# A change to a kernel

A Trainium2 kernel in raw Bass. Each change is traced through the code before it is run; then its result is given, and at the end why.

## The inputs

From the reference program:

~~~python
D_MODEL = 1024
BATCH = 1
SEQ = 256
DEPTH = 2
HEAD_DIM = 64
A_HEADS = 8
A_KV = 2
B_HEADS = 8
B_KV = 2
C_HEADS = 16
D_FF = 2816
GRID_W = 64
Q_BLOCK = 128
WINDOW = 128
NA_KH = 8
NA_KW = 16
ROPE_THETA = 10000.0
EPS = 1e-6
EVEN_IN = (A_HEADS + 2 * A_KV + B_HEADS + 2 * B_KV) * HEAD_DIM
EVEN_OUT = (A_HEADS + B_HEADS) * HEAD_DIM
ODD_IN = 3 * C_HEADS * HEAD_DIM
ODD_OUT = C_HEADS * HEAD_DIM
NEG_INF = -1e30
DEPTH_2 = 1
N_META = 16
BLK = 128
META_BLK = BLK
MLA_HEADS = 6
MLA_Q_RANK = 256
MLA_KV_RANK = 128
MLA_NOPE = 64
MLA_ROPE = 32
MLA_V = 64
DIFF_HEADS = 4
DIFF_QK = 32
DIFF_V = 2 * DIFF_QK
SWA_HEADS = 6
SWA_KV_HEADS = 2
SWA_HD = 64
REL_BUCKETS = 32
REL_MAX_DIST = 128
N_BIAS_HEADS = DIFF_HEADS + SWA_HEADS
D_FF_2 = -(-(8 * D_MODEL) // (3 * 256)) * 256
NEG_INF_2 = -1e30
D_IN = sum(IN_WIDTHS)
IN_OFFSETS = tuple(sum(IN_WIDTHS[:i + 1]) for i in range(len(IN_WIDTHS) - 1))
D_MIX = MLA_HEADS * MLA_V + DIFF_HEADS * DIFF_V + SWA_HEADS * SWA_HD
def setup_inputs(seed=0):
    out = dict(first_inputs(seed))
    for name, value in second_inputs(seed + 1).items():
        if name != "x":
            out[name + "_2"] = value
    return out
def setup_inputs(seed=0):
    import zlib
    import numpy as np
    out = dict(_drawn_inputs(seed))
    spreads = {}
    factors = {'a_q_norm': 5.744,
     'a_k_norm': 6.304,
     'b_sink': 8.0,
     'c_rel_bias': 2.761,
     'attn_norm_2': 3.943,
     'mla_q_norm_2': 8.0,
     'mla_kv_norm_2': 8.0,
     'diff_lambda_2': 64.0,
     'diff_subln_2': 39.177,
     'swa_sinks_2': 43.236,
     'ffn_norm_2': 4.041,
     'final_norm_2': 8.119}
    for name, (base, spread) in spreads.items():
        noise = np.random.default_rng([zlib.crc32(name.encode()), seed]).standard_normal(out[name].shape)
        drawn = base * np.exp(spread * noise) if base else spread * noise
        out[name] = __import__('jax').numpy.asarray(drawn.astype(out[name].dtype))
    for name, factor in factors.items():
        out[name] = (out[name] * factor).astype(out[name].dtype)
    return out
~~~

## The kernel

This version passes the check below. Parts that the changes do not touch are left out, as marked.

~~~python
import math
from contextlib import ExitStack
import numpy as np
import concourse.bass as bass
from concourse import mybir
F32 = mybir.dt.float32
F32R = mybir.dt.float32r
ACT = mybir.ActivationFunctionType
ALU = mybir.AluOpType
AX = mybir.AxisListType
P = 128
D = 1024
SEQ = 256
TT = SEQ // P
# ... lines 15 to 19 left out
AHEAD = 5
# ... lines 21 to 42 left out
PAIRS = 8
IN2_GROUPS = [(0, 416), (416, 512), (928, 512), (1440, 384)]
META_COLS = [(256, 160, 0), (256, 256, 160), (0, 256, 416), (128, 256, 672)]
E_TMP1, E_TMP2, E_KDUP, E_SQ = 512, 640, 768, 1280
# ... lines 47 to 83 left out
        "ident": np.eye(P), "cos1": tiles(c1), "sin1": tiles(s1),
# ... lines 85 to 120 left out
def make_units():
    u = t = b = 0
    even, odd, second = [], [], []
# ... lines 124 to 151 left out
EVEN_U, ODD_U, SECOND_U = make_units()
# ... lines 153 to 186 left out
def build(nc, a, out):
    ctx = ExitStack()
    with ctx:
        def sb(name, shape, dt=F32):
            return ctx.enter_context(nc.sbuf_tensor("sb_" + name, shape, dt))
        def sem(name):
            return ctx.enter_context(nc.semaphore(name))
# ... lines 194 to 229 left out
        gu = ctx.enter_context(nc.psum_tensor("gu", [P, 2, 2, 512], F32))
# ... lines 231 to 236 left out
        ident = const_of("ident")
# ... lines 238 to 276 left out
        sq_sum, mean_sq, rstd = small[:, 0:24], small[:, 24:48], small[:, 48:72]
# ... lines 278 to 281 left out
        lam_e, lam = small[:, 216:218], small[:, 218:219]
        lam_s = small[:, 220:222]
# ... lines 284 to 290 left out
        loaded = [sem(f"loaded{i}") for i in range(RING)]
        gain_rows_loaded, gain_turned, gain_ready = sem("gain_rows_loaded"), sem("gain_turned"), sem("gain_ready")
        gains_loaded, ones_set = sem("gains_loaded"), sem("ones_set")
        bias_loaded = [sem(f"bias_loaded{i}") for i in range(N_BT)]
        x_loaded, consts_loaded, stored, dist_stored = sem("x_loaded"), sem("consts_loaded"), sem("stored"), sem("dist_stored")
        hi_done, lo_done, block_used = sem("hi_done"), sem("lo_done"), sem("block_used")
        squares, pool_step, rstd_ready, xn_ready = sem("squares"), sem("pool_step"), sem("rstd_ready"), sem("xn_ready")
        x_turned, h_hi, h_split, x_updated = sem("x_turned"), sem("h_hi"), sem("h_split"), sem("x_updated")
        inner_squares, inner_added = sem("inner_squares"), sem("inner_added")
        sums_added, sums_made, mean_ready = sem("sums_added"), sem("sums_made"), sem("mean_ready")
        diag6_ready, row6_made, row6_copied, x_scaled = sem("diag6_ready"), sem("row6_made"), sem("row6_copied"), sem("x_scaled")
        meta_squares, meta_rstd, meta_xn_ready, meta_turned = sem("meta_squares"), sem("meta_rstd"), sem("meta_xn_ready"), sem("meta_turned")
        meta_hi, meta_split, out_squares, out_rstd = sem("meta_hi"), sem("meta_split"), sem("out_squares"), sem("out_rstd")
        half_copied, gu_summed, tanh_done, gated_ready = sem("half_copied"), sem("gu_summed"), sem("tanh_done"), sem("gated_ready")
        hidden_ready, hidden_hi, hidden_split = sem("hidden_ready"), sem("hidden_hi"), sem("hidden_split")
        y_first, dve_step, y_bank = sem("y_first"), sem("dve_step"), sem("y_bank")
        proj_ready, head_sums, head_rstd, prep_done = sem("proj_ready"), sem("head_sums"), sem("head_rstd"), sem("prep_done")
        meta_ready, job_done, job_copied = sem("meta_ready"), sem("job_done"), sem("job_copied")
        scores_ready, max_ready, exp_ready = sem("scores_ready"), sem("max_ready"), sem("exp_ready")
        probs_ready, probs_turned, probs_t_ready = sem("probs_ready"), sem("probs_turned"), sem("probs_t_ready")
        pv_done, out_hi, out_split = sem("pv_done"), sem("out_hi"), sem("out_split")
# ... lines 312 to 317 stand in the diff
        tables_ready, diff_hi, diff_split = sem("tables_ready"), sem("diff_hi"), sem("diff_split")
        row_made, row_copied, scaled = sem("row_made"), sem("row_copied"), sem("scaled")
        expanded, ident_loaded = sem("expanded"), sem("ident_loaded")
        diff_copied, latent_made = sem("diff_copied"), sem("latent_made")
        latent_copied, pool_kdup, latent_loaded = sem("latent_copied"), sem("pool_kdup"), sem("latent_loaded")
        NORMS = [0, 1, 2, 3, 4, 5, 7, 8]
        INDEX = {j: i for i, j in enumerate(NORMS)}
        GAIN_AT = {0: 0, 3: 1, 1: 2, 4: 3, 2: 4, 5: 5, 6: 6, 7: 8, 8: 7}
        GAIN_COL = {j: KT * (9 if j == 7 else at) for j, at in GAIN_AT.items()}
        FINAL, INNER, META_NORM = 9, 6, 10
        RSTD_COL = {j: 2 * i for j, i in INDEX.items()} | {FINAL: 16, INNER: 18, META_NORM: 20}
# ... lines 329 to 335 left out
        OUT_ORDER = {"even": (4, 5, 6, 7, 0, 1, 2, 3), "odd": tuple(range(KT)), "second": tuple(range(KT))}
        PLAN = [("norm", 0), ("ffn", 0, 0), ("norm", 1), ("mix", 1, "even"), ("norm", 2), ("ffn", 3, 1),
                ("norm", 3), ("ffn", 4, 2), ("norm", 4), ("mix", 5, "odd"), ("norm", 5), ("ffn", 7, 3),
                ("norm", 7), ("mix", 8, "second"), ("norm", 8), ("ffn", 10, 4)]
        MIX = {
            "even": (a["even_w_in"][0], [], a["even_w_out"][0], EVEN_U, 0),
            "odd": (a["odd_w_qkv"][0], ODD_GROUPS, a["odd_w_out"][0], ODD_U, 2),
            "second": (a["w_in_2"][0], IN2_GROUPS, a["w_out_2"][0], SECOND_U, 4),
# ... lines 344 to 350 stand in the diff
            return work[:, t, c:c + w]
        def jobs_of(kind):
            jobs = []
            if kind in ("diff", "swa", "mla"):
                q0, nq, k0, nk, w, m0, cq, ck, scale = {
                    "diff": (S_DQ, 2, S_DK, 2, P, M_DK, 0, 0, DQK ** -0.5),
                    "swa": (S_SQ, 3, S_KDUP, 2, P, M_KDUP, 2, 2, HD ** -0.5),
                    "mla": (S_Q, 6, S_K, 6, QK, M_K, 5, 4, QK ** -0.5)}[kind]
                for c in range(0, nq, 2):
                    n = min(2, nq - c)
                    jobs.append(([(wcol(t, q0 + w * (c + i), w), i * SEQ + t * P) for i in range(n) for t in range(TT)],
                                 w, n * SEQ, qt[0:w, cq + c:cq + c + n, :], scale))
                for c in range(nk):
                    src = [(wcol(t, k0 + w * c, w), KEY_AT[t]) for t in range(TT)]
# ... lines 365 to 447 left out
        def _(pool):
# ... lines 449 to 463 left out
            def norm_rstd(j):
# ... lines 465 to 468 left out
                if j == 7:
# ... lines 470 to 476 left out
                    nc.gpsimd.tensor_tensor(r7, r7, r6, ALU.mult).then_inc(rstd_ready, 1)
# ... lines 478 to 482 left out
                power(rstd[:, c:c + TT], mean_sq[:, c:c + TT]).then_inc(rstd_ready, 1)
            def rows_rstd(done, count, rows, c, sem_out):
                pool.wait_ge(done, count)
                chain(nc.gpsimd.tensor_scalar(mean_sq[0:rows, c:c + 1], sq_sum[0:rows, c:c + 1], 1.0 / D, EPS, ALU.mult, ALU.add))
                power(rstd[0:rows, c:c + 1], mean_sq[0:rows, c:c + 1], rows).then_inc(sem_out, 1)
            def head_norm(count, c0, c1, width, rows=P):
                pool.wait_ge(head_sums, count)
                chain(nc.gpsimd.tensor_scalar(hmean[0:rows, c0:c1], hsum[0:rows, c0:c1], 1.0 / width, EPS, ALU.mult, ALU.add))
                nc.gpsimd.tensor_tensor(hrstd[0:rows, c0:c1], hmean[0:rows, c0:c1],
                                        minus_half[0:rows, :].broadcast_to([rows, c1 - c0]), ALU.pow).then_inc(head_rstd, 1)
            def query_scales():
# ... lines 494 to 496 left out
                for pair in range(4):
# ... lines 498 to 504 left out
                    nc.gpsimd.tensor_tensor(per_token(hrstd), per_token(hmean), both(r_scale), ALU.mult).then_inc(head_rstd, 1)
# ... lines 506 to 537 left out
            def load_constants():
                pool.dma_start(const[:, P:], a["const"][:, P:N_CONST]).then_inc(consts_loaded, 16)
                for dst, src in [(q_gain, a["a_q_norm"][0]), (k_gain, a["a_k_norm"][0]), (cq_gain, a["mla_q_norm_2"][0]),
# ... lines 541 to 543 left out
                    pool.dma_start(dst, src[None, :].broadcast_to([P, src.shape[0]])).then_inc(consts_loaded, 16)
# ... lines 545 to 553 left out
                pool.dma_start(gain_meta, a["attn_norm_2"][0][None, :].broadcast_to([META, D])).then_inc(consts_loaded, 16)
            def axial_tables():
# ... lines 556 to 565 left out
                ins.then_inc(tables_ready, 1)
# ... lines 567 to 584 left out
            for step in PLAN:
# ... lines 586 to 602 left out
                if step[0] == "mix" and step[2] == "second":
# ... lines 604 to 607 left out
                    pool.wait_ge(proj_ready, 8)
# ... lines 609 to 619 left out
            pool.dma_start(gain_last, a["final_norm_2"][None, :].broadcast_to([P, D])).then_inc(last_gain_loaded, 16)
# ... lines 621 to 623 left out
        def _(act):
            def split_hi(n, slot, loads, w=BLK, first=False):
                act.wait_ge(loaded[slot], 16 * loads)
                if not first:
                    act.wait_ge(block_used, n - RING + 1)
                nc.scalar.activation(w_hi[:, slot, 0:w], w_raw[:, slot, 0:w], ACT.Copy).then_inc(hi_done, 1)
            def split_any(n):
                if n < BLOCKS:
                    split_hi(n, n % RING, n // RING + 1, WIDTH_OF[n], n < RING)
            def norm(j):
# ... lines 634 to 638 left out
                for b in range(4):
                    act.wait_ge(x_updated, 4 * i + b + 1)
                    for k in (2 * b, 2 * b + 1):
                        nc.scalar.activation(act_t[:, k, 0:SEQ], x[:, k, :], ACT.Copy, scale=gain_t[:, g + k:g + k + 1]).then_inc(h_hi, 1)
# ... lines 643 to 645 left out
                    if j > 0:
                        nc.scalar.activation(x_sq[:, b, :], x_bank(b), ACT.Square).then_inc(squares, 1)
                if j == 0:
                    split_any(2)
                    for b in range(4):
                        nc.scalar.activation(x_sq[:, b, :], x_bank(b), ACT.Square).then_inc(squares, 1)
# ... lines 652 to 657 left out
            def meta_square():
                act.wait_ge(consts_loaded, 16 * N_CONSTS)
                c = RSTD_COL[META_NORM]
                nc.scalar.activation(meta_xn[0:META, :], meta_x[0:META, :], ACT.Square, accum_out=sq_sum[0:META, c:c + 1]).then_inc(meta_squares, 1)
# ... lines 662 to 664 left out
            def final_norm():
                for t in range(TT):
                    if t == 0:
                        act.wait_ge(y_first, 1)
                    else:
                        act.wait_ge(block_used, BLOCKS)
# ... lines 671 to 673 left out
            def copy_half(n, b, w):
                act.wait_ge(block_used, n + 1)
                nc.scalar.activation(halves[:, b, w, :], gu[:, b, w, SEQ:2 * SEQ], ACT.Copy).then_inc(half_copied, 1)
            def tanh(tile, b):
                act.wait_ge(scaled, tile * 2 + 1)
                nc.scalar.activation(tanhs[:, b, :], sums[:, b, 0, :], ACT.Tanh, scale=0.5).then_inc(tanh_done, 1)
            def hidden_to_hi(tile, n_free, b, h=None):
                act.wait_ge(hidden_ready, tile + 1)
                if n_free is not None:
                    act.wait_ge(block_used, n_free + 1)
                nc.scalar.activation(hid_t[:, b if h is None else h, 0, :], hidden[:, b, :], ACT.Copy).then_inc(hidden_hi, 1)
            def ffn(n0, tile0):
# ... lines 686 to 702 left out
                with act.Fori(1, FT // 2 - 1) as i:
                    for b in (0, 1):
                        base = i * 6 + (n0 + 3 * b)
                        tile = i * 2 + (tile0 + b)
                        def split(c):
                            uses = (n0 + 3 * b + c) // RING
                            split_hi(base + c, (n0 + 3 * b + c) % RING, i + (uses + 1))
# ... lines 710 to 731 left out
            def copy_jobs(kind, first=0, end=None):
                j0, _ = JOBS[kind]
                for j, (_, rows, w, dst, scale) in list(enumerate(jobs_of(kind)))[first:end]:
# ... lines 735 to 738 left out
                    nc.scalar.activation(dst, src, ACT.Copy, scale=scale).then_inc(job_copied, 1)
            def exp(un):
                act.wait_ge(max_ready, un.u + 1)
                b = un.u % N_PB
                plain = un.bias is None and not un.mask
                if plain:
                    act.wait_ge(head_rstd, 2 + un.out[0])
                    scales = query_scale(un)
                    for t in range(TT):
                        ins = nc.scalar.activation(prob[:, b, t, 0:SEQ], gu[:, un.u % 2, 0, t * SEQ:(t + 1) * SEQ], ACT.Exp,
                                                   scale=scales[:, t:t + 1], bias=neg_max[:, b, t:t + 1], accum_out=p_sum[:, b, t:t + 1])
                    ins.then_inc(exp_ready, 1)
                    return
                for t in range(TT):
                    w = width_of(un, t)
                    ins = nc.scalar.activation(prob[:, b, t, 0:w], prob[:, b, t, 0:w], ACT.Exp,
                                               bias=neg_max[:, b, t:t + 1], accum_out=p_sum[:, b, t:t + 1])
                if un.sink is not None:
                    ins = nc.scalar.activation(e_sink[:, b, :], neg_max[:, b, :], ACT.Exp, bias=sinks[:, un.sink:un.sink + 1])
                ins.then_inc(exp_ready, 1)
# ... lines 759 to 809 left out
            def latent_copy(step):
# ... lines 811 to 814 left out
                elif step < 3:
                    for w in range(2):
                        ins = nc.scalar.activation(wcol(step - 1, S_Q + 288 * w, 288), y[:, 3 * w, 0:288], ACT.Copy)
                else:
                    t = step - 3
                    rows, k_dst, v_dst = (P, wcol(t, S_K, 576), wcol(t, S_V, 384)) if t < 2 else (
# ... lines 821 to 828 left out
            def even_mix(n0):
                t0 = RSTD_COL[1]
                over_rms = [rstd[:, t0 + t:t0 + t + 1] for t in range(TT)]
                split_any(n0 + AHEAD)
                meta_to_hi()
                split_any(n0 + AHEAD + 1)
                act.wait_ge(rstd_ready, INDEX[1] + 1)
                act.wait_ge(block_used, n0 + 2)
# ... lines 837 to 853 stand in the diff
                        act.wait_ge(q_half, c - 1)
                    ins = nc.scalar.activation(raw_q(c), gu[:, 0, 1, 0:SEQ], ACT.Copy)
                    if c >= 4:
                        ins = nc.scalar.activation(work[:, 0, E_QSQ:E_QSQ + SEQ], gu[:, 0, 1, 0:SEQ], ACT.Square)
                    ins.then_inc(raw_copied, 1)
                def split(c):
                    split_any(n0 + AHEAD + 4 + c)
                def keys(i):
                    act.wait_ge(job_done, i + 1)
# ... lines 863 to 887 stand in the diff
                        split(j + 3)
                for k in range(1, KT - 2):
                    split_any(n0 + AHEAD + 12 + k)
            def mix(kind, n0):
                if kind == "even":
                    even_mix(n0)
                    return
                _, groups, _, units, g0 = MIX[kind]
                n = n0 + AHEAD
                t0 = RSTD_COL[NORM_OF[kind]]
                over_rms = [rstd[:, t0 + t:t0 + t + 1] for t in range(TT)]
                for j, (c0, w) in enumerate(groups):
                    for c in range(4):
                        split_any(n)
# ... lines 902 to 904 left out
                    if j == 0:
                        act.wait_ge(rstd_ready, INDEX[NORM_OF[kind]] + 1)
                    act.wait_ge(block_used, n0 + 4 * j + 4)
                    to = c0 if kind != "odd" else c0 - 2 * D
                    for t in range(TT):
                        ins = nc.scalar.activation(wcol(t, to, w), gu[:, j % 2, t, 0:w], ACT.Copy, scale=over_rms[t])
                    ins.then_inc(proj_ready, 1)
# ... lines 912 to 917 left out
                if kind == "second":
                    act.wait_ge(row6_made, 1)
                    nc.scalar.activation(row6, gu[:, 1, 1, 0:SEQ], ACT.Copy).then_inc(row6_copied, 1)
# ... lines 921 to 959 left out
        def _(dve):
# ... lines 961 to 969 left out
            def split_any(n):
                if n < BLOCKS:
                    split_lo(n, n % RING, WIDTH_OF[n])
            def gain_columns():
                dve.wait_ge(gain_turned, 1)
                nc.vector.tensor_copy(gain_t[:, 0:2 * KT], gu[:, 1, 1, 0:2 * KT]).then_inc(gain_ready, 1)
# ... lines 976 to 981 left out
            def to_x(version, b, scale):
# ... lines 983 to 985 left out
                else:
                    if b < 3:
                        dve.wait_ge(y_bank, 3 * (version - 1) + b + 1)
                    else:
                        dve.wait_ge(block_used, BLOCKS_BEFORE[version])
# ... lines 991 to 1025 left out
            def mean_of(j):
                dve.wait_ge(sums_made, INDEX[j] + 1)
                c = RSTD_COL[j]
                if j == 7:
                    c6 = RSTD_COL[INNER]
                    nc.vector.tensor_scalar(mean_sq[:, c6:c6 + TT], y[:, 0, 0:TT], 1.0 / D, EPS, ALU.mult, ALU.add)
                    ins = nc.vector.tensor_scalar(mean_sq[:, c:c + TT], y[:, 0, TT:2 * TT], 1.0 / D, None, ALU.mult)
                else:
                    ins = nc.vector.tensor_scalar(mean_sq[:, c:c + TT], y[:, 0, 0:TT], 1.0 / D, EPS, ALU.mult, ALU.add)
                ins.then_inc(mean_ready, 1)
# ... lines 1036 to 1048 left out
            def meta_to_lo():
                dve.wait_ge(meta_hi, 1)
                nc.vector.tensor_tensor(meta_v[:, :, 1, :], y[:, 2, 0:KT * META].rearrange("p (k c) -> p k c", k=KT),
                                        meta_v[:, :, 0, :].bitcast(F32), ALU.subtract).then_inc(meta_split, 1)
            def final_norm():
                dve.wait_ge(last_gain_loaded, 16)
                for t in range(TT):
                    dve.wait_ge(out_rstd, t + 1)
                    c = RSTD_COL[FINAL] + t
                    nc.vector.scalar_tensor_tensor(out=xn[:, t, :], in0=y[:, 2 * t:2 * t + 2, :].rearrange("p h c -> p (h c)"),
                                                   scalar=rstd[:, c:c + 1], in1=gain_last, op0=ALU.mult, op1=ALU.mult).then_inc(xn_ready, 1)
            def add_half(tile, b, w):
                dve.wait_ge(half_copied, tile * 2 + (w + 1))
                nc.vector.tensor_tensor(sums[:, b, w, :], gu[:, b, w, 0:SEQ], halves[:, b, w, :], ALU.add).then_inc(gu_summed, 1)
# ... lines 1063 to 1137 left out
            def axial_rope(t, c0, heads, which):
                t1 = heads_of(E_TMP1, heads)[:, t]
                v = heads_of(c0, heads)[:, t]
                nc.vector.tensor_tensor(t1, v, axial[:, 2 * which, t, None, :].broadcast_to([P, heads, HD]), ALU.mult)
                t2 = heads_of(E_TMP2, heads)[:, t]
                v, sn, t2h = (z.rearrange("p h (a c) -> p h a c", a=2) for z in
                              (v, axial[:, 2 * which + 1, t, None, :].broadcast_to([P, heads, HD]), t2))
                for c1, c2 in ((0, 16), (16, 0)):
                    ins = nc.vector.tensor_tensor(t2h[:, :, :, c1:c1 + 16], v[:, :, :, c2:c2 + 16], sn[:, :, :, c1:c1 + 16], ALU.mult)
                chain(ins)
                chain(nc.vector.tensor_tensor(t1, t1, t2, ALU.add))
            def over_rms(t, heads, s0, outs, last=False):
                rs = hrstd[:, s0 + t * heads:s0 + (t + 1) * heads]
                for o in outs:
                    ins = nc.vector.tensor_tensor(o, heads_of(E_TMP1, heads)[:, t], rs[:, :, None].broadcast_to([P, heads, HD]), ALU.mult)
                if last:
                    ins.then_inc(prep_done, 1)
                    dve.wait_ge(prep_done, 2)
                else:
                    chain(ins)
            def key_copies(c0):
                dup = work[:, :, c0:c0 + 256].rearrange("p t (v d c) -> p t v d c", v=2, d=2)
                return [dup[:, :, :, d, :] for d in range(2)]
# ... lines 1161 to 1163 left out
            def even_groups(n0):
                def split(i):
                    split_any(n0 + AHEAD + i)
                def query(c):
                    m = c // 4
                    dve.wait_ge(raw_copied, c + 1)
                    if c >= 1:
                        dve.wait_ge(q_ready, c)
# ... lines 1172 to 1174 left out
                def turn_query(c):
                    m = c // 4
                    dve.wait_ge(swapped, c + 1)
                    if m:
                        at = 4 * (c - 4)
                        nc.vector.tensor_copy(hsum[:, at:at + 4], gu[:, 1, 1, SEQ:SEQ + 4]).then_inc(head_sums, 1)
                    chain(nc.vector.scalar_tensor_tensor(out=work[:, 0, E_Q2:E_Q2 + SEQ], in0=gu[:, 1, 1, 0:SEQ],
                                                         scalar=q_gain_swap if m else HD ** -0.5, in1=q_tables[:, m, 1, :],
                                                         op0=ALU.mult, op1=ALU.mult))
                    dve.wait_ge(q_half, c + 1)
# ... lines 1185 to 1238 stand in the diff
                    v = src[:, i] if tiles > 1 else src
                    tmp = prob[0:rows, 0, i, 0:w]
                    ins = nc.vector.tensor_tensor(tmp, v, v, ALU.mult)
                chain(ins)
                nc.vector.tensor_reduce(hsum[0:rows, s0:s0 + tiles], prob[0:rows, 0, 0:tiles, 0:w], AX.X, ALU.add).then_inc(head_sums, 1)
                dve.wait_ge(head_rstd, count)
# ... lines 1245 to 1249 left out
            def second_groups(n0):
                def split(g, c):
                    split_any(n0 + AHEAD + 4 * g + c)
                for c in range(4):
                    split(0, c)
                    if c == 2:
                        mean_of(7)
                dve.wait_ge(proj_ready, 5)
                latent_norm(work[:, :, S_CQ:S_CQ + 256], 6, 0, cq_gain, P, TT, 256)
                split(1, 0)
# ... lines 1260 to 1268 left out
            def latent_rope():
# ... lines 1270 to 1283 left out
                nc.vector.tensor_copy(dst, m_one[:, 0].broadcast_to([META, MLA_H, ROT])).then_inc(prep_done, 1)
            def scores(un):
# ... lines 1286 to 1293 left out
                if un.bias is None and not un.mask:
                    chain(nc.vector.tensor_reduce(neg_max[:, b, :], src[:, :, 0:SEQ], AX.X, ALU.max, negate=True))
                    dve.wait_ge(head_rstd, 2 + un.out[0])
# ... lines 1297 to 1313 left out
            def normalise(un):
                b = un.u % N_PB
                dve.wait_ge(exp_ready, un.u + 1)
                if un.sink is not None:
                    chain(nc.vector.tensor_tensor(p_sum[:, b, :], p_sum[:, b, :], e_sink[:, b, :], ALU.add))
                chain(nc.vector.reciprocal(p_rcp[:, b, :], p_sum[:, b, :]))
                if un.diff and un.diff[1]:
                    chain(nc.vector.tensor_scalar(p_rcp[:, b, :], p_rcp[:, b, :], lam, None, ALU.mult))
                    for t in range(TT):
                        w = width_of(un, t)
                        ins = nc.vector.scalar_tensor_tensor(out=prob[:, b, t, 0:w], in0=prob[:, b, t, 0:w], scalar=p_rcp[:, b, t:t + 1],
                                                             in1=prob[:, (b - 1) % N_PB, t, 0:w], op0=ALU.mult, op1=ALU.add)
                else:
                    for t in range(TT):
                        w = width_of(un, t)
                        ins = nc.vector.tensor_scalar(prob[:, b, t, 0:w], prob[:, b, t, 0:w], p_rcp[:, b, t:t + 1], None, ALU.mult)
                if un.t is not None:
                    ins.then_inc(probs_ready, 1)
                else:
                    chain(ins)
# ... lines 1334 to 1355 left out
            def to_heads(c, n0):
                dve.wait_ge(block_used, n0 + 9 + c)
# ... lines 1358 to 1390 left out
            def diff_scale():
                dve.wait_ge(head_rstd, 9)
# ... lines 1393 to 1404 left out
            def sinks_lambda_distances():
# ... lines 1406 to 1409 left out
                nc.vector.tensor_reduce(lam_s, lam_prod.rearrange("p (a c) -> p a c", a=2), AX.X, ALU.add).then_inc(lam_sums, 1)
# ... lines 1411 to 1415 left out
            def finish_lambda():
                dve.wait_ge(lam_exp, 1)
                chain(nc.vector.tensor_tensor(lam, lam_e[:, 1:2], lam_e[:, 0:1], ALU.subtract))
                chain(nc.vector.tensor_scalar(lam, lam, -LAM_INIT, None, ALU.add))
            def mix(kind, n0):
# ... lines 1421 to 1436 left out
                for k in range(KT - 2 - (kind != "second")):
                    split_any(n)
# ... lines 1439 to 1444 left out
            scale = 1.0
            for step in PLAN:
                if step[0] in ("ffn", "mix"):
                    next_n = FIRST[step[1] + (2 if step[0] == "mix" else 1)] + AHEAD if step[1] < 10 else BLOCKS
                if step[0] == "norm":
                    j = step[1]
                    boundary(j, scale)
                    add_squares(j)
                    if j == 0:
                        for n in range(2, AHEAD):
                            split_lo(n, n)
                    else:
# ... lines 1457 to 1463 stand in the diff
                if step[0] == "ffn":
                    ffn(FIRST[step[1]], FT * step[2])
                    scale = 0.5
                if step[0] == "mix":
                    mix(step[2], FIRST[step[1]])
                    scale = 1.0
            final_norm()
        @block.tensor
        def _(pe):
            def first_transposes():
                pe.wait_ge(ident_loaded, 16)
                pe.wait_ge(gain_rows_loaded, 16)
                nc.tensor.transpose(gu[:, 1, 1, 0:2 * KT], gain_rows[0:2 * KT, :], ident[0:2 * KT, 0:2 * KT]).then_inc(gain_turned, 1)
                pe.wait_ge(x_loaded, 16 * TT)
                for b in range(4):
                    for c in range(2):
                        k = 2 * b + c
                        for t in range(TT):
                            ins = nc.tensor.transpose(y[:, b, c * SEQ + t * P:c * SEQ + (t + 1) * P], x_rows[:, t, k * P:(k + 1) * P], ident)
                    ins.then_inc(x_turned, 1)
            def other_gains():
                pe.wait_ge(gains_loaded, 16 * 5)
                pe.wait_ge(x_updated, 4)
                nc.tensor.transpose(y[:, 3, 0:9 * KT], gain_rows[:, :], ident[0:9 * KT, 0:9 * KT]).then_inc(gain_turned, 1)
            def column_sums(j):
                pe.wait_ge(sums_added, INDEX[j] + 1)
                if j == 7:
                    pe.wait_ge(inner_added, 1)
                for s in range(2 if j == 7 else 1):
                    for t in range(TT):
                        for c in range(2):
                            ins = nc.tensor.matmul(y[:, 0, s * TT + t:s * TT + t + 1], sq_acc[:, s, c * SEQ + t * P:c * SEQ + (t + 1) * P],
                                                   ones[:, 0:1], start=(c == 0), stop=(c == 1))
                ins.then_inc(sums_made, 1)
            def first_tile(n, j):
                i = INDEX[j]
                for k in range(KT):
                    pe.wait_ge(h_split, 8 * i + k + 1)
                    for w in range(2):
# ... lines 1503 to 1512 left out
                        if k == KT - 1:
                            ins.then_inc(block_used, 1)
            def gate_up(n, slot, tile, b, between=None):
                for w in range(2):
# ... lines 1517 to 1530 left out
                    ins.then_inc(block_used, 1)
            def cols_block(n, slot, rhs_hi, rhs_lo, first):
# ... lines 1533 to 1540 left out
                ins.then_inc(block_used, 1)
            def half_block(n, kind, at, banks):
                pair = OUT_ORDER[kind][at]
                z = out_pair(kind, pair)
                s = (n + at) % RING
                pe.wait_ge(out_split, PAIRS_AFTER[kind] - KT + at + 1)
                pe.wait_ge(lo_done, n + at + 1)
                for b in banks:
                    for c in range(2):
                        cols = slice((2 * b + c) * P, (2 * b + c + 1) * P)
                        for i, (part, rhs) in enumerate(((w_hi, z[:, 0:SEQ]), (w_hi, z[:, SEQ:]), (w_lo, z[:, 0:SEQ]))):
                            ins = nc.tensor.matmul(mixed(kind, b)[:, c * SEQ:(c + 1) * SEQ], part[:, s, cols], rhs,
                                                   start=(at == 0 and c == 0 and i == 0), stop=False, skip_group_check=True)
                if banks[-1] == 3:
                    ins.then_inc(block_used, 1)
            def last_cols(n, parts, order, done, kind="second"):
                waited = []
                for f, b in order:
# ... lines 1559 to 1572 left out
                    if b == 3:
                        ins.then_inc(block_used, 1)
            def last_rows(n, parts, done):
                for t in range(TT):
                    tok = slice(t * P, (t + 1) * P)
                    for f, (lhs_hi, lhs_lo) in enumerate(parts):
# ... lines 1579 to 1589 left out
                        if t == TT - 1:
                            ins.then_inc(block_used, 1)
            def rows_block(n, slot, lhs_hi, lhs_lo):
# ... lines 1593 to 1600 left out
                ins.then_inc(block_used, 1)
# ... lines 1602 to 1607 left out
            def ffn(n0, tile0, j):
# ... lines 1609 to 1615 left out
                def rstd_to_row():
                    c = RSTD_COL[j]
                    pe.wait_ge(rstd_ready, INDEX[j] + 1)
# ... lines 1619 to 1651 left out
            def project(kind, n0, j):
                _, groups, _, _, g0 = MIX[kind]
                for g, (c0, w) in enumerate(groups):
                    if g >= 2:
                        pe.wait_ge(proj_ready, g0 + g - 1)
                    if kind == "second" and g >= 2:
                        pe.wait_ge(meta_ready, g - 1)
                    for q in range(4):
# ... lines 1660 to 1664 left out
                        for kk in range(2):
                            k = 2 * q + kk
                            if g == 0:
                                pe.wait_ge(h_split, 8 * INDEX[j] + k + 1)
# ... lines 1669 to 1683 left out
                        ins.then_inc(block_used, 1)
                        if (g, q) == (0, 2):
                            column_sums(j)
                        if kind == "odd" and (g, q) == (1, 0):
                            c = RSTD_COL[j]
                            pe.wait_ge(rstd_ready, INDEX[j] + 1)
# ... lines 1690 to 1693 left out
            def bank_free(j):
                if j >= 4:
                    pe.wait_ge(job_copied, j - 3)
# ... lines 1697 to 1743 left out
            def odd_chunk(c, n0):
# ... lines 1745 to 1747 left out
                if c < 2:
                    pe.wait_ge(proj_ready, MIX["odd"][4] + c + 1)
# ... lines 1750 to 1757 left out
                ins.then_inc(block_used, 1)
# ... lines 1759 to 1792 left out
            def odd_attention(n0):
                pair = lambda j: ODD_U[2 * j:2 * j + 2]
                for j in range(-2, PAIRS):
# ... lines 1796 to 1811 left out
                    if j < PAIRS - 2:
                        odd_chunk(2 * j + 5, n0)
                    if j == PAIRS - 2:
                        half_block(n0 + 24, "odd", 2, (0, 1))
                half_block(n0 + 24, "odd", 5, (0, 1))
                pair_values(pair(PAIRS - 1))
            def even_rows(n0, g):
                for q in range(2):
# ... lines 1820 to 1822 left out
                    for kk in range(4):
                        k = 4 * q + kk
                        if g == 0:
                            pe.wait_ge(h_split, 8 * INDEX[1] + k + 1)
                        for t in range(TT):
                            hi = act_t[:, k, t * P:(t + 1) * P]
                            lo = act_t[:, k, SEQ + t * P:SEQ + (t + 1) * P]
                            for i, (lhs, part) in enumerate(((hi, w_hi), (hi, w_lo), (lo, w_hi))):
                                ins = nc.tensor.matmul(gu[:, 1 - g, 0, t * SEQ:(t + 1) * SEQ], lhs, part[:, s, kk * SEQ:(kk + 1) * SEQ],
                                                       start=(k == 0 and t == 0 and i == 0), stop=(k == KT - 1 and i == 2), skip_group_check=True)
                    ins.then_inc(block_used, 1)
# ... lines 1834 to 1839 stand in the diff
                pe.wait_ge(lo_done, n + 1)
                if c:
                    pe.wait_ge(raw_copied, c)
                for k in range(KT):
                    cols = slice(k * P, (k + 1) * P)
                    hi, lo = act_t[:, k, 0:SEQ], act_t[:, k, SEQ:]
                    for i, (part, rhs) in enumerate(((w_hi, hi), (w_hi, lo), (w_lo, hi))):
                        ins = nc.tensor.matmul(gu[:, 0, 1, 0:SEQ], part[:, s, cols], rhs,
                                               start=(k == 0 and i == 0), stop=(k == KT - 1 and i == 2))
                ins.then_inc(block_used, 1)
# ... lines 1850 to 1856 stand in the diff
                                       start=True, stop=True, skip_group_check=True)
                if c >= 4:
                    for t in range(TT):
                        ins = nc.tensor.matmul(gu[:, 1, 1, SEQ + 2 * t:SEQ + 2 * t + 2], work[:, 0, E_QSQ + t * P:E_QSQ + (t + 1) * P], of_head,
                                               start=False, stop=True, skip_group_check=True)
                ins.then_inc(swapped, 1)
# ... lines 1863 to 1869 stand in the diff
                                                  wcol(t, E_KDUP + 256 * (1 - i) + P * v), ident)
                ins.then_inc(job_done, 1)
            def even_mix(n0):
                pair = lambda j: EVEN_U[2 * j:2 * j + 2]
                def scores_of(j):
                    pe.wait_ge(proj_ready, 2)
                    pe.wait_ge(job_copied, 1 if j < 4 else 2)
# ... lines 1877 to 1900 stand in the diff
                    if j + 2 < PAIRS:
                        swap_query(j + 2)
                    if j == PAIRS - 1:
                        half_block(n0 + 12, "even", 4, (0, 1))
                    for un in pair(j):
                        pair_turn(un)
# ... lines 1907 to 1917 stand in the diff
                pe.wait_ge(probs_ready, un.t + 1)
                if un.t >= 1:
                    pe.wait_ge(probs_t_ready, un.t)
                b = un.u % N_PB
                if un.u < SECOND_U[0].u:
                    for c in range(2):
                        for t in range(TT):
                            at = c * SEQ + t * P
                            ins = nc.tensor.transpose(y[:, 0, at:at + P], prob[:, b, t, c * P:(c + 1) * P], ident)
                else:
                    for t, key, at in ((0, 0, 0), (1, 0, P), (1, KEY_AT[1], SEQ)):
                        nc.tensor.transpose(y[:, 0, at:at + P], prob[:, b, t, key:key + P], ident)
                    for t in range(TT):
                        ins = nc.tensor.transpose(y[0:META, 1, t * P:(t + 1) * P], prob[:, b, t, META_AT:META_AT + META], ident)
# ... lines 1932 to 1980 left out
            def attention(units, jobs):
                turned = None
                for i, un in enumerate(units):
                    if i + 2 < len(units):
                        unit_scores(units[i + 2])
                    if i == 0:
                        pe.wait_ge(job_copied, jobs)
# ... lines 1988 to 2003 left out
            def distance_biases():
                pe.wait_ge(consts_loaded, 16 * N_CONSTS)
                pe.wait_ge(x_updated, 4 * INDEX[1] + 4)
# ... lines 2007 to 2014 left out
            def mix(kind, n0, j):
# ... lines 2016 to 2018 left out
                if kind == "second":
                    pe.wait_ge(proj_ready, MIX[kind][4] + len(groups))
                def first_scores(first_kind, count):
                    pe.wait_ge(job_copied, JOBS[first_kind][0] + count)
                    unit_scores(units[0])
                    unit_scores(units[1])
                if kind == "second":
                    pe.wait_ge(meta_ready, 4)
                    pe.wait_ge(diag6_ready, 1)
                    nc.tensor.matmul(gu[:, 1, 1, 0:SEQ], ones, diag6, start=True, stop=True).then_inc(row6_made, 1)
# ... lines 2029 to 2085 left out
~~~

## The check

Each version is built for the chip and then run in the instruction-level simulator with its race detector on. The run must end, and the outputs must be finite and agree with the reference within bounds. A version can fail by a data race, a semaphore race, a deadlock, NaN or inf, wrong values, a read of memory that it has not written, or a refusal by the build. The simulator fills memory that was never written with NaN and refuses most reads of bytes that still belong to an earlier tile.

## Change 1, to the kernel above

~~~diff
--- before.py
+++ after.py
@@ -312,6 +312,7 @@
         last_gain_loaded = sem("last_gain_loaded")
         q_table_loaded, even_row_made, even_row_copied = sem("q_table_loaded"), sem("even_row_made"), sem("even_row_copied")
         raw_copied, swapped, q_half, q_ready = sem("raw_copied"), sem("swapped"), sem("q_half"), sem("q_ready")
+        keys_squared = sem("keys_squared")
         qk_ready, odd_row_made, odd_row_copied = sem("qk_ready"), sem("odd_row_made"), sem("odd_row_copied")
         near_gathered, near_loaded, near_masked, near_stored = sem("near_gathered"), sem("near_loaded"), sem("near_masked"), sem("near_stored")
         lam_sums, lam_exp, dist_done, dist_ready = sem("lam_sums"), sem("lam_exp"), sem("dist_done"), sem("dist_ready")
@@ -344,7 +345,7 @@
         }
         LATENT_STEPS = [(2, 2), (2, 3), (3, 0), (3, 1), (3, 2), (3, 3)]
         BIASES = {"odd": (0, 16), "second": (16, N_BIAS)}
-        FFN_NORMS = [0, 2, 3, 5, 8]
+        MEANS_AT_ONCE = [0, 1, 2, 3, 5, 8]
         NORM_OF = {"even": 1, "odd": 4, "second": 7}
         BLOCKS_BEFORE = {1: FIRST[1], 2: FIRST[3], 3: FIRST[4], 4: FIRST[5], 5: FIRST[7], 6: FIRST[8], 7: FIRST[10]}
         def wcol(t, c, w=P):
@@ -837,17 +838,16 @@
                 for t in range(TT):
                     ins = nc.scalar.activation(wcol(t, 2 * P, 2 * P), gu[:, 1, 0, t * SEQ:(t + 1) * SEQ], ACT.Copy, scale=over_rms[t])
                 ins.then_inc(proj_ready, 1)
-                split_any(n0 + AHEAD + 2)
                 act.wait_ge(even_row_made, 1)
                 nc.scalar.activation(row6, y[:, 0, 0:SEQ], ACT.Copy).then_inc(even_row_copied, 1)
-                for t in range(TT):
-                    nc.scalar.activation(wcol(t, E_SQ), gu[:, 0, 0, t * SEQ:t * SEQ + P], ACT.Square, scale=over_rms[t])
+                split_any(n0 + AHEAD + 2)
+                act.wait_ge(lam_sums, 1)
+                nc.scalar.activation(lam_e, lam_s, ACT.Exp).then_inc(lam_exp, 1)
+                split_any(n0 + AHEAD + 3)
+                act.wait_ge(block_used, n0 + 4)
                 for t in range(TT):
                     ins = nc.scalar.activation(wcol(t, 0, 2 * P), gu[:, 0, 0, t * SEQ:(t + 1) * SEQ], ACT.Copy, scale=over_rms[t])
                 ins.then_inc(proj_ready, 1)
-                split_any(n0 + AHEAD + 3)
-                act.wait_ge(lam_sums, 1)
-                nc.scalar.activation(lam_e, lam_s, ACT.Exp).then_inc(lam_exp, 1)
                 def raw(c):
                     act.wait_ge(block_used, n0 + 4 + c + 1)
                     if c >= 2:
@@ -863,25 +863,27 @@
                     act.wait_ge(dist_stored, 16)
                     at = 2 - 2 * i
                     nc.scalar.activation(kt[:, at:at + 2, 0:SEQ], gu[:, 1, 1, :].rearrange("p (a c) -> p a c", a=2), ACT.Copy).then_inc(job_copied, 1)
+                keys(0)
                 raw(0)
+                for t in range(TT):
+                    ins = nc.scalar.activation(wcol(t, E_SQ), wcol(t, 0), ACT.Square)
+                ins.then_inc(keys_squared, 1)
                 split(0)
-                keys(0)
                 raw(1)
                 split(1)
+                raw(2)
                 exp(EVEN_U[0])
                 exp(EVEN_U[1])
-                raw(2)
                 split(2)
                 for j in range(PAIRS):
-                    if j + 1 < PAIRS:
-                        exp(EVEN_U[2 * j + 2])
                     copy_probs(EVEN_U[2 * j])
                     copy_probs(EVEN_U[2 * j + 1])
                     if j + 1 < PAIRS:
+                        exp(EVEN_U[2 * j + 2])
                         exp(EVEN_U[2 * j + 3])
                     if j + 3 < PAIRS:
                         raw(j + 3)
-                    if j == 1:
+                    if j == 2:
                         keys(1)
                     finish_unit(EVEN_U[2 * j + 1])
                     if j + 3 <= PAIRS:
@@ -1185,54 +1187,52 @@
                     nc.vector.tensor_tensor(qt[:, (c + 4) % 8, :], work[:, 0, E_Q1:E_Q1 + SEQ], work[:, 0, E_Q2:E_Q2 + SEQ],
                                             ALU.add).then_inc(q_ready, 1)
                 split(0)
+                meta_to_lo()
                 sinks_lambda_distances()
-                meta_to_lo()
-                split(1)
-                mean_of(1)
-                split(2)
                 dve.wait_ge(proj_ready, 1)
                 rope_b(2 * P, 2, key_copies(E_KDUP + 256)).then_inc(prep_done, 1)
-                split(3)
                 dve.wait_ge(even_row_copied, 1)
                 dve.wait_ge(q_table_loaded, 16)
                 for s in range(2):
                     ins = nc.vector.tensor_tensor(q_tables[:, 0, s, :], q_tables[:, 0, s, :], row6, ALU.mult)
                 chain(ins)
+                split(1)
+                split(2)
                 query(0)
-                split(4)
+                split(3)
                 turn_query(0)
                 query(1)
-                dve.wait_ge(proj_ready, 2)
+                dve.wait_ge(keys_squared, 1)
                 head_sums_of(E_SQ, 2, 16)
-                split(5)
-                turn_query(1)
                 scores(EVEN_U[0])
                 scores(EVEN_U[1])
+                split(4)
+                turn_query(1)
                 query(2)
                 normalise(EVEN_U[0])
                 normalise(EVEN_U[1])
-                split(6)
+                split(5)
                 for j in range(PAIRS):
                     if j + 1 < PAIRS:
                         scores(EVEN_U[2 * j + 2])
                         scores(EVEN_U[2 * j + 3])
                     if j + 2 < PAIRS:
                         turn_query(j + 2)
+                    if j + 3 <= PAIRS:
+                        split(j + 6)
                     if j + 1 < PAIRS:
                         normalise(EVEN_U[2 * j + 2])
+                        normalise(EVEN_U[2 * j + 3])
                     if j + 3 < PAIRS:
                         query(j + 3)
-                    if j == 0:
-                        dve.wait_ge(tables_ready, 1)
-                        for t in range(TT):
-                            axial_rope(t, 0, 2, 1)
-                            if t == 0:
-                                dve.wait_ge(head_rstd, 1)
-                            over_rms(t, 2, 16, [z[:, t] for z in key_copies(E_KDUP)], t == 1)
-                    if j + 1 < PAIRS:
-                        normalise(EVEN_U[2 * j + 3])
+                    if j < 2:
+                        if j == 0:
+                            dve.wait_ge(tables_ready, 1)
+                            dve.wait_ge(head_rstd, 1)
+                        axial_rope(j, 0, 2, 1)
+                        over_rms(j, 2, 16, [z[:, j] for z in key_copies(E_KDUP)], j == 1)
                     pair_lo(EVEN_U[2 * j + 1])
-                    if j + 3 <= PAIRS:
+                    if j + 3 == PAIRS:
                         split(j + 7)
             def latent_norm(src, count, s0, gain_v, rows, tiles, w):
                 for i in range(tiles):
@@ -1457,7 +1457,7 @@
                         split_any(next_n - 2)
                     if j == 0:
                         other_gains()
-                    if j in FFN_NORMS:
+                    if j in MEANS_AT_ONCE:
                         mean_of(j)
                     if j > 0:
                         split_any(next_n - 1)
@@ -1834,6 +1834,16 @@
                     if (g, q) == (0, 0):
                         distance_biases()
                         meta_transposes()
+                        column_sums(1)
+                    if (g, q) == (0, 1):
+                        row_of_rstd()
+            def row_of_rstd():
+                c = RSTD_COL[1]
+                pe.wait_ge(rstd_ready, INDEX[1] + 1)
+                for t in range(TT):
+                    ins = nc.tensor.matmul(y[:, 0, t * P:(t + 1) * P], rstd[:, c + t:c + t + 1].broadcast_to([P, P]), ident,
+                                           start=True, stop=True)
+                ins.then_inc(even_row_made, 1)
             def even_query(c, n0):
                 n = n0 + 4 + c
                 s = n % RING
@@ -1850,7 +1860,7 @@
             def swap_query(c):
                 pe.wait_ge(q_table_loaded, 16)
                 pe.wait_ge(raw_copied, c + 1)
-                pe.wait_ge(job_copied, 1 if c < 4 else 2)
+                pe.wait_ge(job_copied, 1 if c < 5 else 2)
                 if c:
                     pe.wait_ge(q_ready, c)
                 ins = nc.tensor.matmul(gu[:, 1, 1, 0:SEQ], q_swaps[:, c // 4, :], raw_q(c),
@@ -1863,7 +1873,7 @@
             def turn_keys(i):
                 pe.wait_ge(prep_done, i + 1)
                 if i:
-                    pe.wait_ge(q_ready, 4)
+                    pe.wait_ge(q_ready, 5)
                 for v in range(2):
                     for t in range(TT):
                         ins = nc.tensor.transpose(gu[:, 1, 1, v * SEQ + t * P:v * SEQ + (t + 1) * P],
@@ -1877,24 +1887,17 @@
                     pe.wait_ge(q_ready, j + 1)
                     pair_scores(pair(j))
                 even_rows(n0, 0)
-                column_sums(1)
                 even_rows(n0, 1)
+                turn_keys(0)
                 even_query(0, n0)
-                c = RSTD_COL[1]
-                pe.wait_ge(rstd_ready, INDEX[1] + 1)
-                for t in range(TT):
-                    ins = nc.tensor.matmul(y[:, 0, t * P:(t + 1) * P], rstd[:, c + t:c + t + 1].broadcast_to([P, P]), ident,
-                                           start=True, stop=True)
-                ins.then_inc(even_row_made, 1)
-                turn_keys(0)
                 even_query(1, n0)
                 swap_query(0)
+                even_query(2, n0)
                 pe.wait_ge(dist_ready, 1)
                 pe.wait_ge(meta_split, 1)
                 pe.wait_ge(even_row_copied, 1)
                 scores_of(0)
                 swap_query(1)
-                even_query(2, n0)
                 for j in range(PAIRS):
                     if j + 1 < PAIRS:
                         scores_of(j + 1)
@@ -1907,11 +1910,16 @@
                     if j + 3 < PAIRS:
                         even_query(j + 3, n0)
                     if j == 5:
+                        pe.wait_ge(raw_copied, PAIRS)
+                        half_block(n0 + 12, "even", 0, (0,))
+                        half_block(n0 + 12, "even", 1, (0,))
                         pe.wait_ge(q_ready, PAIRS)
-                    if j >= 5:
-                        for at in {5: (0, 1), 6: (2, 3), 7: (5,)}[j]:
+                        half_block(n0 + 12, "even", 0, (1,))
+                        half_block(n0 + 12, "even", 1, (1,))
+                    if j > 5:
+                        for at in {6: (2, 3), 7: (5,)}[j]:
                             half_block(n0 + 12, "even", at, (0, 1))
-                    if j == 1:
+                    if j == 2:
                         turn_keys(1)
                     pair_values(pair(j))
             def turn_probs(un):
~~~

### Trace

1. The diff, in order.
   - A semaphore `keys_squared` is added.
   - Norm 1 joins `MEANS_AT_ONCE`.
   - ACT `even_mix`: the row6 copy moves up. The 0:2P projection copy now waits `block_used >= n0 + 4`. The squares into E_SQ move after `keys(0)` and `raw(0)`, and read `wcol(t, 0)` instead of PSUM. `raw(2)` moves before the first exps, `exp` after `copy_probs`, `keys(1)` to j == 2.
   - DVE `even_groups`: `mean_of(1)` is gone, the splits are renumbered, `keys_squared` is awaited, and the axial rope is spread over j = 0, 1.
   - DVE norm step: `mean_of(1)` runs there.
   - PE: `column_sums(1)` and `row_of_rstd` move inside `even_rows(n0, 0)` (y bank 0). `turn_keys(0)` precedes `even_query(0)`, and `even_query(2)` precedes `scores_of(0)`. `turn_keys(1)` moves to j == 2 with `q_ready` 5. The half blocks at 0 and 1 are split by bank.

2. Does `mean_of(1)` in the norm step hang? DVE waits `sums_made >= INDEX[1] + 1` = 2. PE supplies it after block (0,0), `distance_biases()` and `meta_transposes()`. The first needs `x_updated` 8, which precedes `mean_of`. The meta transposes need normalised meta rows, whose producer and its place lie in lines left out. The printed lines show no cycle. `sums_added` comes from `add_squares(1)`, which precedes the mean.

3. y bank 0: the column sums land in columns 0 and 1 and `mean_of` reads them. `row_of_rstd` then overwrites the bank after `rstd_ready` 2, which Pool makes from the mean. DVE's read is therefore ordered before the overwrite. ACT copies the row and PE waits `even_row_copied` 1 before `scores_of(0)`. This closes provided the distance copies, left out, do not use bank 0.

4. ACT start: rows g=0 go to `gu[:, 1, 0]` and finish at block_used n0+2, matching the first copy. Rows g=1 go to `gu[:, 0, 0]` and finish at n0+4, matching the new wait. Formerly `even_row_made` covered that wait, since the PE row came after both groups. The row now comes after block n0+1, so the explicit wait is needed, and it is present. The `lam_sums` wait is supplied by DVE after `meta_to_lo`, which needs only `meta_hi`, issued earlier on ACT. No cycle shows.

5. First keys: DVE waits `proj_ready` 1, ropes and gives `prep_done` 1. PE `turn_keys(0)` fills `gu[:, 1, 1]`, `job_done` 1. ACT `keys(0)` copies, then `raw(0)` waits n0+5, which PE gives in `even_query(0)`. PE `swap_query(0)` waits `raw_copied` 1 and `job_copied` 1, so it does not overwrite the key bank early. `even_query(1)` waits `raw_copied` 1 and `even_query(2)` waits 2, so `gu[:, 0, 1]` is free each time.

6. The moved squares. The write is `nc.scalar.activation(wcol(t, 0, 2 * P), gu[:, 0, 0, ...], ACT.Copy, scale=over_rms[t])`, with `ins.then_inc(proj_ready, 1)` on the second, making 2. The read is `nc.scalar.activation(wcol(t, E_SQ), wcol(t, 0), ACT.Square)`. Both run on ACT and read-after-write columns 0:128 of `work`. Is completion of the write ordered before the read? ACT does not wait for `proj_ready` 2 in between.

7. Could another engine carry that completion to ACT?
   - `keys(0)` waits `job_done` 1. PE got there through `prep_done` 1, and DVE's `rope_b` waited only `proj_ready` 1, which is the other half of the columns.
   - `dist_stored` 16 concerns the distance table. Its issuing lines are left out, and the work begins in PE block (0,0).
   - `raw(0)` waits `block_used` n0+5. `even_query(0)` shows `lo_done` n0+5 and, for c = 0, no `raw_copied` wait. It writes `gu[:, 0, 1]` and reads `act_t`, so it needs nothing of projection group 1.
   - PE first waits `proj_ready` 2 in `scores_of(0)`, after all of these.
   - DVE's old `dve.wait_ge(proj_ready, 2)` is removed and was no help to ACT anyway.
   No printed path carries the second increment back.

8. Does the queue itself order it? ACT is a strict FIFO, but the Trainium skill's vector page says its missing-semaphore stale read also occurs for a ScalarE accumulator output used by the next ScalarE operation, and that the compiler needs a semaphore for a same-engine read-after-write. One intervening operation removed the staleness it measured. Here `keys(0)` and `raw(0)` intervene, so silicon may well read good data. That is timing rather than a semaphore edge. The earlier form squared `gu[:, 0, 0]` directly, and `raw(c)` for c >= 4 likewise squares PSUM, so neither makes this dependency. A race detector counting semaphore order has nothing to order this pair by.

9. `keys_squared` itself: ACT increments once after both squares and DVE waits 1 before `head_sums_of(E_SQ, 2, 16)`. E_SQ is 1280 and wide enough. The consumer is ordered. The fault in step 6 lies upstream of it.

10. First exps: PE `even_query(2)` waits `raw_copied` 2. ACT `raw(2)` waits `q_half` 1, and the work behind that belongs to query 0. DVE `query(1)` follows `turn_query(0)`, and `turn_query(1)` follows the scores, while PE's `scores_of(0)` needs only `q_ready` 1. No cycle.

11. Loop j=0: ACT `copy_probs` of units 0 and 1 precedes `exp` 2 and 3. PE runs `scores_of(1)`, `swap_query(2)`, then the turns. DVE scores 2 and 3, turns query 2, splits, then normalises 2 and 3 after those exps. ACT's copies need PE turns of already normalised units, so the order advances.

12. Second keys: DVE's rope for t=1 at j=1 raises `prep_done` to 2 and waits 2. At j=2 PE issues `swap_query(4)`, and DVE's `turn_query(4)` makes `q_ready` 5. `turn_keys(1)` waits 5, so the head sums and swapped values in `gu[:, 1, 1]` have been read. ACT `keys(1)` at j=2 makes `job_copied` 2. `scores_of(4)` and `swap_query(5)`, both at j=3, wait 2. Counts agree.

13. Tail, j=5: bank 0 half blocks wait `raw_copied` 8 and bank 1 waits `q_ready` 8. The start flag at `at == 0` comes once per bank. Neither call ends in bank 3, so `block_used` is unchanged. j=6 takes 2 and 3, j=7 takes 5. DVE splits j+6 for j=0..5 are 6..11, and at j=5 also 12. With 0..5 beforehand this is contiguous.

14. The waits and counts of the new schedule agree in the printed lines. What stays open is the ACT square reading `wcol(t, 0)` with no wait on the copies that write it. It occurs on every schedule and is met early in the even mix. The forecast is a data race on `work` columns 0:128. The remaining doubt is whether the detector counts ScalarE's own order with two operations between, and whether the left-out distance lines supply an edge.

Verdict before the run: it fails with a data race (chance of passing: 27 in 100).

### Result

The version failed with a data race.

~~~text
RaceCondition: Single-core race (core 0)
READ(sb_work) without proper synchronization with prior op WRITE(sb_work) which is Activation instruction #203, but this READ is only synchronized with Activation instructions through #198.
Prior Instruction I-1131 : ACT Activation wait:S[block_used]>=70 out=[dt.float32@sb_work_set:[[7744, 128], [1, 256]]] in=[dt.float32@gu_set:[[2048, 128], [1, 256]], 0, dt.float32@sb_small_set+50:[[512, 128], [1, 1]], 0] func=ActivationFunctionType.Copy 
Current Instruction I-1138 : ACT Activation out=[dt.float32@sb_work_set+1280:[[7744, 128], [1, 128]]] in=[dt.float32@sb_work_set:[[7744, 128], [1, 128]], 0, 1, 0] func=ActivationFunctionType.Square 
~~~

## Trying a fix

Step 6 found this. I-1138 is the first square, reading `work` columns 0:128 into 1280; its unsynchronised writer is I-1131, ACT copy #203, beyond the covered #198. ACT needs its own wait on `proj_ready` 2, placed directly before the squares.

~~~diff
--- before.py
+++ after.py
@@ -866,4 +866,5 @@
                 keys(0)
                 raw(0)
+                act.wait_ge(proj_ready, 2)
                 for t in range(TT):
                     ins = nc.scalar.activation(wcol(t, E_SQ), wcol(t, 0), ACT.Square)
~~~

The second copy raises `proj_ready` to 2, so the wait covers both copies, and `keys_squared` then carries that order to DVE's rope. It cannot deadlock, because ACT issued both copies earlier, and the next `proj_ready` increment comes from ACT after the wait. The remaining risk is a later fault in the rearranged loop or in left-out lines, which the first race hid; passing is more likely than not. Chance of passing: 77 in 100.

The patched version passed the check.

The pass confirms that the wait cures the reported race, and no second fault showed in the simulator; the patched version was not run on a chip. The wait orders ACT's squares after both copies and keeps the whole rearranged schedule. The printed lines of the change show no other place with the same slip.

## Why change 1 failed

The deciding rule, in line with the message and the Trainium skill's Vector page, is that a same-engine read-after-write on ACT needs a wait or an explicit drain even though ACT issues in order. Before the change the squares read PSUM `gu[:, 0, 0]`, not `work`, and ACT's `even_row_made` wait ordered them after PE's writes.

Harm on a chip is unclear and not run. The skill measured stale reads between consecutive operations, and one intervening DVE operation removed them. Here three ACT operations separate each copy from its square.

The trace in hindsight. The forecast was right, by the right cause. Steps 6 and 7 decided it: the pair of accesses, then the absence of a path back through `job_done` or `block_used`.

The two operations of step 14 are those that stand between the two copies and the two squares. Each dependent pair has three between: for t=0, the t=1 copy, `keys(0)` and `raw(0)`; for t=1, `keys(0)`, `raw(0)` and the t=0 square.

The result settles both of step 14's doubts: the checker does not accept ACT's own issue order, and the left-out distance lines supply no edge.

Steps 2, 3 and 7 rested partly on left-out lines (meta rows, distance copies, `dist_stored`).

To carry over. When an operation is changed to read bytes that an earlier operation of the same engine wrote, look for a wait on that engine that cannot be met before the write has completed. A wait on another engine's semaphore counts only if its chain includes that completion.
